# A change to a kernel

A Trainium2 kernel in Tile. Each change is traced through the code before it is run; then its result is given, and at the end why.

## The inputs

From the reference program:

~~~python
D_MODEL = 1024
BATCH = 1
SEQ = 512
DEPTH = 1
MEM_LEN = 256
RMS_EPS = 1e-6
SB_HEADS = 16
SB_HEAD_DIM = 64
SB_WIDTH = SB_HEADS * SB_HEAD_DIM
SB_BLOCK = 128
SSM_EXPAND = 2
SSM_INNER = SSM_EXPAND * D_MODEL
SSM_HEAD_DIM = 64
SSM_HEADS = SSM_INNER // SSM_HEAD_DIM
SSM_GROUPS = 4
SSM_STATE = 128
SSM_CONV = 4
SSM_CHUNK = 128
SSM_CONV_DIM = SSM_INNER + 2 * SSM_GROUPS * SSM_STATE
XA_HEADS = 4
XA_HEAD_DIM = D_MODEL // XA_HEADS
FFN_HIDDEN = ((8 * D_MODEL + 767) // 768) * 256
IN_SIZES = (SB_WIDTH, SB_WIDTH, SB_WIDTH, SSM_INNER, SSM_CONV_DIM, SSM_HEADS, D_MODEL, D_MODEL)
IN_WIDTH = 3 * SB_WIDTH + SSM_INNER + SSM_CONV_DIM + SSM_HEADS + 2 * D_MODEL
D_MIX = D_MODEL
ATT_HEADS = 8
ATT_KV_HEADS = 2
ATT_HEAD_DIM = 64
WINDOW = 128
ATT_BLOCK = 128
GLA_HEADS = 4
GLA_DK = 64
GLA_DV = 128
GLA_GATE_RANK = 16
GLA_TAU = 16.0
GLA_CHUNK = 64
PEER_HEADS = 8
PEER_QDIM = 256
N_KEYS = 128
N_EXPERTS = N_KEYS * N_KEYS
PEER_TOPK = 16
PEER_BLOCK = 128
NORM_EPS = 1e-6
def setup_inputs(seed=0):
    out = dict(first_inputs(seed))
    for name, value in second_inputs(seed + 1).items():
        if name != "x":
            out[name + "_2"] = value
    return out
def setup_inputs(seed=0):
    import zlib
    import numpy as np
    out = dict(_drawn_inputs(seed))
    spreads = {}
    factors = {'conv_b': 6.051,
     'g_ssm_norm': 4.271,
     'g_post_mix': 3.417,
     'g_pre_xa': 4.412,
     'g_mem': 2.973,
     'g_post_xa': 4.338,
     'g_pre_ffn': 4.05,
     'g_post_ffn': 5.765,
     'b_ada_2': 7.166,
     'norm1_w_2': 8.0,
     'attn_sinks_2': 35.856,
     'gla_gate_up_2': 2.737,
     'gla_gate_bias_2': 8.0,
     'gla_norm_w_2': 8.0,
     'norm2_w_2': 8.0,
     'peer_wq_2': 7.557,
     'peer_subkeys_2': 7.551,
     'peer_u_2': 8.0,
     'peer_v_2': 7.494,
     'final_norm_w_2': 7.352}
    for name, (base, spread) in spreads.items():
        noise = np.random.default_rng([zlib.crc32(name.encode()), seed]).standard_normal(out[name].shape)
        drawn = base * np.exp(spread * noise) if base else spread * noise
        out[name] = __import__('jax').numpy.asarray(drawn.astype(out[name].dtype))
    for name, factor in factors.items():
        out[name] = (out[name] * factor).astype(out[name].dtype)
    return out
~~~

## The kernel

This version passes the check below. Parts that the changes do not touch are left out, as marked.

~~~python
from contextlib import ExitStack
import numpy as np
import concourse.bass as bass
import concourse.tile as tile
from concourse import bacc, mybir
from concourse.bass_utils import run_bass_kernel_spmd
F32 = mybir.dt.float32
F32R = mybir.dt.float32r
BF = mybir.dt.bfloat16
I32 = mybir.dt.int32
U32 = mybir.dt.uint32
AF = mybir.ActivationFunctionType
OP = mybir.AluOpType
AX = mybir.AxisListType
PSUM = bass.MemoryType.PSUM
DRAM = bass.MemoryType.DRAM
S, D, T4 = 512, 1024, 4
EPS = 1e-6
NEG = -1e30
HID = 2816
NHID = HID // 128
TOPK = 16
NPK = 8
class Split:
    def __init__(self, hi, lo):
        self.hi, self.lo = hi, lo
    def __getitem__(self, idx):
        return Split(self.hi[idx], self.lo[idx])
class Kern:
    def __init__(self, tc, ctx, ins, out):
        self.tc, self.nc, self.I, self.out, self.pend, self.early = tc, tc.nc, ins, out, [], []
        pool = lambda **k: ctx.enter_context(tc.tile_pool(**k))
# ... lines 33 to 36 left out
        self.pa = pool(name="pa", bufs=4, space=PSUM)
        self.dp = pool(name="dram", bufs=1, space=DRAM)
        nc = self.nc
        self.ident = self.cp.tile([128, 128], F32, name="ident")
        self.negh = self.cp.tile([128, 1], F32, name="negh")
        nc.vector.memset(self.negh, -0.5)
    def big(self, pool):
        return Split(pool.tile([128, 8, 512], F32R, name="hi"), pool.tile([128, 8, 512], F32R, name="lo"))
    def open_norm(self, ctx, bufs=2):
        self.rows = ctx.enter_context(self.tc.tile_pool(name="rows", bufs=bufs, reuse_waits="tile"))
    def sub(self, out, a, b):
        self.nc.vector.tensor_tensor(out, a, b, op=OP.subtract)
    def mul(self, out, a, b):
        self.nc.vector.tensor_tensor(out, a, b, op=OP.mult)
    def add(self, out, a, b):
        self.nc.vector.tensor_tensor(out, a, b, op=OP.add)
    def stt(self, out, a, s, b, op0, op1):
        return self.nc.vector.scalar_tensor_tensor(out, a, s, b, op0=op0, op1=op1)
    def act(self, out, in_, f, **k):
        return self.nc.scalar.activation(out, in_, f, **k)
    def psum(self):
        return self.pa.tile([128, 512], F32, name="pa")
    def gsum(self):
        return self.pg.tile([128, 512], F32, name="pg")
    def row_dma(self, t, src, n, eng=None):
        (eng or self.nc.gpsimd).dma_start(t, bass.AP(tensor=src.tensor, offset=src.offset, ap=[[0, 128], [1, n]]))
    def row(self, name, eng=None):
        t = self.rows.tile([128, D], F32, name="row")
        self.row_dma(t, self.I[name], D, eng)
        return t
    def split_to(self, dst, src, scale=None):
        if scale is None:
            self.hi_last = self.act(dst.hi, src, AF.Copy)
            return self.nc.vector.tensor_tensor(dst.lo, src, dst.hi.bitcast(F32), op=OP.subtract)
        else:
            self.act(dst.hi, src, AF.Copy, scale=scale)
            self.stt(dst.lo, src, scale, dst.hi.bitcast(F32), OP.mult, OP.subtract)
    def wload(self, src, n=1024):
        s = self.wp.tile([128, 1024], F32, name="ws", bufs=4)
        self.nc.sync.dma_start(s[:, :n], src)
        return s[:, :n]
    def wsplit(self, s, pool=None, lo_pool=False, dst=None):
        pool = pool or self.wp
        n = s.shape[-1]
        if dst is not None:
            w = Split(*(t.rearrange("p a b -> p (a b)") for t in (dst.hi, dst.lo)))
        else:
            w = Split(pool.tile([128, 1024], F32R, name="wh")[:, :n], pool.tile([128, 1024], F32R, name="wl")[:, :n])
        self.split_last = self.act(w.hi, s, AF.Copy)
        eng = self.nc.gpsimd if lo_pool else self.nc.vector
        eng.tensor_tensor(w.lo, s, w.hi.bitcast(F32), op=OP.subtract)
        return w
    def weight(self, src, n=1024, pool=None, lo_pool=False):
        return self.wsplit(self.wload(src, n), pool, lo_pool)
    def mm3(self, ps, a, b, first, last):
        mm = self.nc.tensor.matmul
        mm(ps, a.hi, b.hi, start=first, stop=False)
        mm(ps, a.hi, b.lo, start=False, stop=False)
        mm(ps, a.lo, b.hi, start=False, stop=last)
    def tmode(self, ps, w, hT, m=128, nk=8, first=True, last=True):
        for k in range(nk):
            self.mm3(ps, w[:, k * m:(k + 1) * m], hT[:, k, :], first and k == 0, last and k == nk - 1)
    def staggered(self, ws, hT):
        pss = [self.gsum() for _ in ws]
        for h in range(2):
            for i, w in enumerate(ws):
                self.tmode(pss[i][:, h * 256:h * 256 + 256], w, hT[:, :, h * 256:h * 256 + 256])
                if i in (0, 1 if h else len(ws) - 1):
                    self.flush()
        return pss
    def nmode(self, ps, ws, hT, tt, k0=0, first=True, last=True):
        n = 2 * len(ws)
        for k in range(n):
            w = ws[k // 2][:, (k % 2) * 512:(k % 2 + 1) * 512]
            self.mm3(ps, hT[:, k0 + k, tt * 128:(tt + 1) * 128], w, first and k == 0, last and k == n - 1)
    def rstd(self, parts, n, pool=None):
        nc = self.nc
        ss = self.sm.tile([128, 4], F32, name="ss", bufs=6)
        for i, p in enumerate(parts):
            junk = (pool or self.rows).tile([128, p.shape[-1]], BF, name="junk", bufs=1)
            self.sq_last = self.act(junk, p, AF.Square, accum_out=ss[:, i:i + 1])
        if len(parts) == 2:
            nc.gpsimd.tensor_tensor(ss[:, 0:1], ss[:, 0:1], ss[:, 1:2], op=OP.add)
        nc.gpsimd.tensor_scalar(ss[:, 2:3], ss[:, 0:1], 1.0 / n, EPS, op0=OP.mult, op1=OP.add)
        self.pow_last = nc.gpsimd.tensor_tensor(ss[:, 3:4], ss[:, 2:3], self.negh, op=OP.pow)
        return ss[:, 3:4]
    def transpose_split(self, src, dst, tt, k0=0, nk=8):
        for h in range(0, nk, 4):
            p = self.psum()
            for j in range(4):
                self.nc.tensor.transpose(p[:, j * 128:(j + 1) * 128], src[:, (h + j) * 128:(h + j + 1) * 128], self.ident)
            self.tr_last = self.split_to(dst[:, k0 + h:k0 + h + 4, tt * 128:(tt + 1) * 128], p.rearrange("p (k t) -> p k t", k=4))
    def norm_rows(self, x, row, shift=None, keep=None):
        r = self.rstd([x], D)
        h = keep if keep is not None else self.rows.tile([128, D], F32, name="hn", bufs=2)
        self.stt_last = self.stt(h, x, r, row, OP.mult, OP.mult)
        if shift is not None:
            self.add(h, h, shift)
        return h
    def norm_T(self, x, row, dst, tt, shift=None, keep=None, wait=False):
        self.pend.append((self.norm_rows(x, row, shift, keep), dst, tt))
        if not wait:
            self.flush()
    def flush(self):
        if self.pend:
            self.transpose_split(*self.pend.pop(0))
    def post_norm(self, pss, row, x):
        r = self.rstd(pss, D)
        for i, p in enumerate(pss):
            sl = slice(i * 512, (i + 1) * 512)
            self.stt(p, p, r, row[:, sl], OP.mult, OP.mult)
            self.add(x[:, sl], x[:, sl], p)
    def log1p(self, pool, e, out, shape, tag):
        nc = self.nc
        s = pool.tile(shape, F32, name=tag + "s", bufs=1)
        q = pool.tile(shape, F32, name=tag + "q", bufs=1)
# ... lines 153 to 161 left out
def stick_breaking(K, hT, oT, wv, fill):
    tc, nc, I = K.tc, K.nc, K.I
    with ExitStack() as st:
        p1 = st.enter_context(tc.tile_pool(name="sb1", bufs=1, reuse_waits="tile"))
        p2 = st.enter_context(tc.tile_pool(name="sb2", bufs=2, reuse_waits="tile"))
        mask = p1.tile([128, 512], F32, name="sbm")
        strict = p1.tile([128, 128], F32, name="strict")
# ... lines 169 to 171 left out
        v = p1.tile([128, T4, 1024], F32, name="v")
        kls = []
        for i in range(2):
            kls.append(p1.tile([128, 2, 512], F32R, name=f"kl{i}"))
            nc.gpsimd.memset(kls[i].bitcast(F32), 0.0)
        Pt = []
        for i in range(3):
            t = p1.tile([128, 513], F32, name=f"P{i}")
# ... lines 180 to 189 left out
        def project(hp, nm):
            ps = K.gsum()
            K.tmode(ps, K.weight(I["w_" + nm][hp]), hT)
            t = p2.tile([128, 2, 512], F32R, name=nm + "2")
# ... lines 194 to 204 left out
        def weights(h):
# ... lines 206 to 209 left out
            for tb in range(4):
# ... lines 211 to 216 left out
                be = p2.tile([128, n], F32, name=f"be{tb}", bufs=3)
                om = p2.tile([128, 512], F32, name="om")
                K.act(om[:, lo:], pz[:, lo:], AF.Sigmoid, scale=-0.125)
                K.act(be, pz[:, lo:], AF.Sigmoid, scale=0.125)
                P = Pt[cnt % 3]
# ... lines 222 to 228 left out
        def turn(h, rows, scs):
            for sc in scs:
                pt = K.psum()
                for tb in range(sc, 4):
                    nc.tensor.transpose(pt[:, tb * 128:(tb + 1) * 128], rows[tb][:, sc * 128:(sc + 1) * 128], K.ident)
                w = wT[h, sc] = p2.tile([128, 512 - sc * 128], F32, name=f"wT{sc}")
                if sc % 2:
                    nc.vector.tensor_copy(w, pt[:, sc * 128:])
                else:
                    K.act(w, pt[:, sc * 128:], AF.Copy)
        def values(hp):
            po = K.gsum()
            for sc in range(4):
                for j in range(2):
                    h = 2 * hp + j
                    nc.tensor.matmul(po[half[j], sc * 128:], v[:, sc, h * 64:h * 64 + 64], wT.pop((h, sc)), start=(sc == 0), stop=(sc == 3))
            K.split_to(oT[:, hp, :], po)
# ... lines 246 to 261 left out
def ssd_steps(K, hT, p):
    tc, nc, I = K.tc, K.nc, K.I
    scr = K.dp.tile([32, 512], F32, name="scr_acs")
    scr2 = K.dp.tile([32, 4], F32, name="scr_cd")
    nat = p.tile([128, 4, 128], F32, name="nat")
    cd = p.tile([128, 32, 4], F32, name="cd")
    with tc.tile_pool(name="dtp", bufs=1, reuse_waits="tile") as pd:
        reset = pd.tile([32, 512], F32, name="reset")
        nc.gpsimd.dma_start(reset, I["reset"][:32])
        hv = pd.tile([32, 2], F32, name="hv")
        nc.gpsimd.dma_start(hv[:, 0:1], I["dt_bias"])
        nc.gpsimd.dma_start(hv[:, 1:2], I["a_log"])
        na = pd.tile([32, 1], F32, name="na")
# ... lines 275 to 279 left out
        xd = pd.tile([32, 512], F32, name="xd")
        ed = pd.tile([32, 512], F32, name="ed")
        stk = pd.tile([128, 512], F32, name="stk")
        K.act(xd, ps[:32], AF.Identity, bias=hv[:, 0:1])
        K.act(ed, xd, AF.Abs)
        K.act(ed, ed, AF.Exp, scale=-1.0)
        l1 = pd.tile([32, 512], F32, name="l1")
# ... lines 287 to 290 left out
        acs = pd.tile([32, 512], F32, name="acs")
# ... lines 292 to 308 left out
def ssd(K, hT, acc, steps, last, merge):
    scr, nat, cd = steps
    tc, nc, I = K.tc, K.nc, K.I
    with ExitStack() as st:
        p1 = st.enter_context(tc.tile_pool(name="sd1", bufs=1, reuse_waits="tile"))
        amask = p1.tile([128, 128], F32, name="amask")
        nc.gpsimd.dma_start(amask, I["ssd_mask"])
        cw = p1.tile([128, 24, 4], F32, name="cw")
        nc.gpsimd.dma_start(cw, I["conv_w"])
        cb = p1.tile([128, 24], F32, name="cb")
# ... lines 319 to 321 left out
        dskip = p1.tile([128, 32], F32, name="dskip")
        K.row_dma(dskip, I["d_skip"], 32)
        p2 = st.enter_context(tc.tile_pool(name="sd2", bufs=2, reuse_waits="tile"))
        def conv(w, f, out):
            ps = K.gsum()
            K.tmode(ps, w, hT)
            t = p2.tile([128, 512], F32, name="cv")
            K.act(t, ps, AF.Identity, scale=cw[:, f, 3:4], bias=cb[:, f:f + 1])
            for d in (1, 2, 3):
                K.stt(t[:, d:], ps[:, :512 - d], cw[:, f, 3 - d:4 - d], t[:, d:], OP.mult, OP.add)
            h = p2.tile([128, 512], F32, name="th")
            K.act(h, t, AF.Tanh)
            K.stt(out, h, 1.0, t, OP.add, OP.mult)
        def bc(ap, n):
            return ap[:, :, None].to_broadcast([128, ap.shape[1], n])
        v8 = lambda t: t.rearrange("p (e d) -> p e d", e=8)
        def front(g):
            d = {}
            d["BT"] = p2.tile([128, 512], F32, name="BT")
            d["CT"] = p2.tile([128, 512], F32, name="CT")
            d["xn"] = p2.tile([128, 4, 512], F32, name="xn")
            d["sz"] = p1.tile([128, 4, 512], F32, name="sz")
# ... lines 344 to 348 left out
            def turn(i):
                pt = K.psum()
                for c in range(4):
                    nc.tensor.transpose(pt[:, c * 128:(c + 1) * 128], xsT[i][:, c * 128:(c + 1) * 128], K.ident)
                K.act(d["xn"][:, :, i * 128:(i + 1) * 128], pt.rearrange("p (c f) -> p c f", c=4), AF.Copy)
            for i in range(4):
                xsT.append(p2.tile([128, 512], F32, name="xsT", bufs=3))
# ... lines 356 to 361 left out
            for tt in range(T4):
                ps = K.gsum()
                K.nmode(ps, ws, hT, tt)
                h = p2.tile([128, 512], F32, name="th")
# ... lines 366 to 370 left out
        def chunk(g, c, d, S0, yT, grow):
# ... lines 372 to 375 left out
            ab = p2.tile([128, 8, 128], F32, name="ab")
# ... lines 377 to 380 left out
            cbt = p2.tile([128, 256], F32, name="cbt")
            K.act(cbt[:, 128:], pc[:, 128:256], AF.Copy)
            K.mul(cbt[:, :128], pc[:, :128], amask)
            E = p2.tile([128, 8, 128], F32, name="E")
# ... lines 385 to 389 left out
            if c < 3:
                xw = p2.tile([128, 512], F32, name="xw", bufs=1)
# ... lines 392 to 394 left out
                S1 = p2.tile([128, 512], F32, name="St")
# ... lines 396 to 400 left out
            xc_ = p2.tile([128, 512], F32, name="xc")
# ... lines 402 to 405 left out
            if c > 0:
                pyo = K.psum()
                nc.tensor.matmul(pyo, CT[:, sl], S0, start=True, stop=True)
                ty = p2.tile([128, 512], F32, name="ty", bufs=1)
# ... lines 410 to 438 left out
        for g in range(4):
            nxt = front(g + 1) if g < 3 else last()
            dn = next(nxt)
            S0 = None
            yT = Split(p1.tile([128, 4, 512], F32R, name="yTh"), p1.tile([128, 4, 512], F32R, name="yTl"))
            grow = p2.tile([128, 512], F32, name="grow", bufs=1)
            K.row_dma(grow, I["g_ssm_norm"][g * 512:(g + 1) * 512], 512)
            for c in range(4):
                S0 = chunk(g, c, d, S0, yT, grow)
                next(nxt)
                K.transpose_split(d["xn"][:, c, :], yT, c, nk=4)
            branch(g, yT)
            d = dn
def nmode_pairs(K, name, nk, hT, pool, done, loads=lambda dh: None):
    ws, begun, K.early = [], [K.early] if K.early else [], []
    for dh in range(2):
# ... lines 455 to 457 left out
    def part(tt, dh):
        ps = K.gsum()
        K.nmode(ps, ws[dh], hT, tt)
        return ps
    ahead = [part(tt, 0) for tt in range(2)]
    for tt in range(T4):
        a = ahead[tt] if tt < 2 else part(tt, 0)
        if tt > 1:
            K.flush()
        done(tt, [a, part(tt, 1)])
def block1_mix(K, hT):
    tc, nc, I = K.tc, K.nc, K.I
    scr = K.dp.tile([8, 128, 512], F32, name="scr_br")
    with ExitStack() as st:
        with tc.tile_pool(name="b1x", bufs=4, reuse_waits="tile") as px, ExitStack() as sn:
            K.open_norm(sn)
            xs, wv = [], []
            def load_x(tt):
                xs.append(px.tile([128, 1024], F32, name="xt"))
                for i, eng in enumerate((nc.sync, nc.sync if tt else nc.scalar)):
                    eng.dma_start(xs[tt][:, i * 512:(i + 1) * 512], I["x"][tt * 128:(tt + 1) * 128, i * 512:(i + 1) * 512])
            load_x(0)
            nc.gpsimd.dma_start(K.ident, I["ident"])
            row = K.rows.tile([128, D], F32, name="row")
# ... lines 482 to 500 left out
        pst = st.enter_context(tc.tile_pool(name="b1s", bufs=1, reuse_waits="tile"))
        with tc.tile_pool(name="b1o", bufs=1, reuse_waits="tile") as po:
            oT = K.big(po)
            gates = {}
            def gate(m):
                pgt = K.gsum()
                K.tmode(pgt, K.weight(I["w_ga"][m]), hT)
                gates[m] = po.tile([128, 512], F32, name="gt", bufs=8)
                K.act(gates[m], pgt, AF.Tanh, scale=0.5)
            stick_breaking(K, hT, oT, wv, gate)
            steps = ssd_steps(K, hT, pst)
            for m in range(8):
                pb = K.gsum()
                K.tmode(pb, K.weight(I["w_br_att"][m]), oT)
                t = po.tile([128, 512], F32, name="am", bufs=2)
                K.stt(t, gates[m], 1.0, pb, OP.add, OP.mult)
                nc.scalar.dma_start(scr[m], t)
        def last():
            yield
            for m in range(8):
                pgt = K.gsum()
                K.tmode(pgt, K.weight(I["w_gs"][m]), hT)
                gates.append(pacc.tile([128, 512], F32, name="gs", bufs=8))
                K.act(gates[m], pgt, AF.Tanh, scale=0.5)
                t = pacc.tile([128, 512], F32, name="ga", bufs=1)
                nc.sync.dma_start(t, scr[m])
                K.stt(acc[:, m, :], gates[m], 1.0, acc[:, m, :], OP.add, OP.mult)
                K.add(acc[:, m, :], acc[:, m, :], t)
                if m % 2:
                    yield
        pacc = st.enter_context(tc.tile_pool(name="b1acc", bufs=1, reuse_waits="tile"))
        acc = pacc.tile([128, 8, 512], F32, name="acc")
        mT, gates = K.big(K.pA), []
        def merge(m, ps):
            K.stt(ps, gates[m], 1.0, ps, OP.add, OP.mult)
            K.add(acc[:, m, :], acc[:, m, :], ps)
            K.split_to(mT[:, m, :], acc[:, m, :], scale=0.5)
        ssd(K, hT, acc, steps, last, merge)
    return mT
def mem_norm(K, p, room):
    mT = Split(p.tile([128, 8, 256], F32R, name="mmh"), p.tile([128, 8, 256], F32R, name="mml"))
    row = K.row("g_mem")
    for t in range(2):
        x = room[:, t, :]
        K.nc.scalar.dma_start(x, K.I["mem"][t * 128:(t + 1) * 128, :])
        K.norm_T(x, row, mT, t, keep=x, wait=True)
    return mT
def mem_kv(K, mT, kT, v):
    I = K.I
# ... lines 550 to 553 left out
    for dh in range(2):
        pss = [K.gsum() for _ in range(2)]
        for k in range(4):
            w = K.weight(I["w_xv"][dh, k])
            for t in range(2):
                K.nmode(pss[t], [w], mT, t, k0=2 * k, first=k == 0, last=k == 3)
        for t in range(2):
            K.split_to(v[:, t, dh * 512:(dh + 1) * 512], pss[t])
def queries(K, p, hT):
    w = K.I["w_xq"]
    pss = K.staggered([K.weight(w[i]) for i in range(4)], hT)
    for h in range(4):
        q = Split(p.tile([128, 2, 512], F32R, name="xq"), K.rows.tile([128, 2, 512], F32R, name="hn", bufs=2))
# ... lines 567 to 574 left out
def cross_attention(K, p, pp, first, qs, kT, v, oT):
    nc = K.nc
    for h in range(4):
# ... lines 578 to 582 left out
        pT = Split(*(pp.tile([128, 2, 512], F32R, name="pT" + n) for n in "hl"))
        es = []
        for tt in range(T4):
# ... lines 586 to 590 left out
            s = p.tile([128, 4], F32, name="xs", bufs=4)
            nc.vector.tensor_reduce(s[:, 0:1], ps[:, :256], axis=AX.X, op=OP.max)
            nc.vector.tensor_scalar(s[:, 1:2], s[:, 0:1], -0.0625, None, op0=OP.mult)
            e = p.tile([128, 256], F32, name="xe", bufs=4)
# ... lines 595 to 608 left out
def swiglu(K, hT, side, last, done):
    tc, nc, I = K.tc, K.nc, K.I
    parts, k = [], 0
    for n in (6, 6, 5, 5):
        parts.append(list(range(k, k + n)))
        k += n
    with ExitStack() as st:
        wd = st.enter_context(tc.tile_pool(name="ffw", bufs=3, reuse_waits="tile"))
        act = K.big(K.pA)
        pa = st.enter_context(tc.tile_pool(name="ffa", bufs=1, reuse_waits="tile"))
        acc = pa.tile([128, T4, 1024], F32, name="facc")
        acts = {}
        def hidden(m, pss=None):
            if pss is None:
                pss = []
                for nm in ("w_gate", "w_up"):
                    pss.append(K.gsum())
                    K.tmode(pss[-1], K.weight(I[nm][m]), hT)
            pg_, pu = pss
            s = pa.tile([128, 512], F32, name="fs", bufs=2)
            K.act(s, pg_, AF.Silu)
            K.mul(s, s, pu)
            acts[m] = act[:, m % 8, :]
            K.split_to(acts[m], s)
            for _ in range(3):
                next(side, None)
        def down(i):
            ws = [K.weight(I["w_down"][m], pool=wd if n >= 3 else None) for n, m in enumerate(parts[i])]
            for tt in range(T4):
                pss = []
                for dh in range(2):
                    ps = K.psum()
                    cs = slice(dh * 512, (dh + 1) * 512)
                    for n, m in enumerate(parts[i]):
                        K.mm3(ps, acts[m][:, tt * 128:(tt + 1) * 128], ws[n][:, cs], n == 0, n == len(ws) - 1)
                    if i == 0:
                        K.act(acc[:, tt, cs], ps, AF.Copy)
                    else:
                        K.add(acc[:, tt, cs], acc[:, tt, cs], ps)
                if i == len(parts) - 1:
                    done(tt, [acc[:, tt, :]])
        first = K.staggered([K.weight(I[nm][m]) for m in range(2) for nm in ("w_gate", "w_up")], hT)
        for i, ms in enumerate(parts):
            for n, m in enumerate(ms):
                hidden(m, first[2 * m:2 * m + 2] if m < 2 else None)
                if n == 0 and i:
                    down(i - 1)
        last()
        down(len(parts) - 1)
def condition(K):
    K.silu_c = c = K.cp.tile([128, 3, 8], F32, name="c")
    one = K.cp.tile([128, 1], F32, name="one")
    K.nc.vector.memset(one, 1.0)
    K.ones = K.cp.tile([128, 1], F32R, name="ones")
    K.nc.vector.tensor_copy(K.ones, one)
    with K.tc.issue_after(K.hi_last.ins):
        K.nc.scalar.dma_start(c[:, 0, :], K.I["c"])
        K.act(c[:, 1, :], c[:, 0, :], AF.Silu)
def modulation(K):
    nc, I = K.nc, K.I
    K.scr_mod = scr = K.dp.tile([1, 6144], F32, name="scr_mod")
    c, ones = K.silu_c, K.ones
    hn = lambda: K.rows.tile([128, D], F32, name="hn", bufs=2)
    for s in range(6):
        a = hn()
        for k in range(8):
            w = K.wload(I["w_ada"][s, k])
            if k == 0:
                with K.tc.issue_after(K.tr_last.ins) if s == 0 else ExitStack():
                    nc.vector.tensor_scalar(a, w, c[:, 1, 0:1], None, op0=OP.mult)
            else:
                K.stt(a, w, c[:, 1, k:k + 1], a, OP.mult, OP.add)
            yield
        a = K.wsplit(a)
        b = hn()[0:1, :]
        nc.scalar.dma_start(b, I["b_ada"][s * D:(s + 1) * D][None, :])
        for i in range(2):
            ps = K.psum()
            sl = slice(i * 512, (i + 1) * 512)
            nc.tensor.matmul(ps[0:1, :], ones, a.hi[:, sl], start=True, stop=False)
            nc.tensor.matmul(ps[0:1, :], ones, a.lo[:, sl], start=False, stop=True)
            K.add(b[:, sl], b[:, sl], ps[0:1, :])
        if s in (1, 4):
            g = hn()[0:1, :]
            nc.scalar.dma_start(g, I["norm1_w" if s < 3 else "norm2_w"][None, :])
            K.stt(b, b, 1.0, g, OP.add, OP.mult)
        nc.scalar.dma_start(scr[:, s * D:(s + 1) * D], b)
        yield
def mod_row(K, i, pool=None):
    t = (pool or K.rows).tile([128, D], F32, name="row")
    K.row_dma(t, K.scr_mod[0, i * D:(i + 1) * D], D, K.nc.scalar)
    return t
def gla_gates(K, q, hT, b):
    nc, I = K.nc, K.I
    reset = q.tile([128, 512], F32, name="reset")
    nc.gpsimd.dma_start(reset, I["reset"])
    gu = q.tile([16, 256], F32, name="gu")
    nc.gpsimd.dma_start(gu, I["gate_up"])
    gb = q.tile([128, 2], F32, name="gb")
# ... lines 708 to 710 left out
    lr = q.tile([16, 512], F32, name="lr")
    K.act(lr, ps[:16], AF.Copy)
    x = q.tile([128, 2, 512], F32, name="x")
# ... lines 714 to 717 left out
    e = q.tile([128, 2, 512], F32, name="e")
    K.act(e, x, AF.Abs)
    K.act(e, e, AF.Exp, scale=-1.0)
    l = q.tile([128, 2, 512], F32, name="l")
# ... lines 722 to 726 left out
def window_attention(K, q, pq, qT, kT, vT, mixT):
    nc, I = K.nc, K.I
    mask = q.tile([128, 256], F32, name="wm")
    nc.gpsimd.dma_start(mask, I["win_mask"])
    sink = q.tile([128, 8], F32, name="sink")
# ... lines 732 to 735 left out
    v = pq.tile([128, 512], F32, name="av").rearrange("p (c f) -> p c f", c=4)
    K.act(v, pt.rearrange("p (c f) -> p c f", c=4), AF.Copy)
    for n in range(4):
        lo = 0 if n else 128
        nk = 256 - lo
        sc = q.tile([128, 8, 256], F32, name="sc")
# ... lines 742 to 750 left out
        s = q.tile([128, 5, 8], F32, name="st", bufs=2)
# ... lines 752 to 768 left out
        for sb in range(lo // 128, 2):
            pTs = []
            for kv in range(2):
# ... lines 772 to 774 left out
                pTs.append(q.tile([128, 512], F32, name="pT", bufs=4))
# ... lines 776 to 780 left out
def gla_scores(K, A, lm, zp, b, gq, gk):
    nc = K.nc
    def scores(l, r, c, put, s=(0, 128), t=(0, 128)):
        ls, rs = (slice(c * 128 + u[0], c * 128 + u[1]) for u in (s, t))
        pss = [K.psum()[:, :256].rearrange("p (i t) -> p i t", i=2)[slice(*s), :, slice(*t)] for _ in range(2)]
        for i in range(2):
            for j, ps in enumerate(pss):
                hp = slice(j * 64, j * 64 + 64)
                nc.tensor.matmul(ps[:, i, :], l[hp, i, ls], r[hp, i, rs], start=True, stop=True)
        for j, ps in enumerate(pss):
            put(A[c].rearrange("p (i j) t -> p j i t", j=2)[slice(*s), j, :, slice(*t)], ps)
    def level(li):
        w = 64 >> li
        Z = zp.tile([128, 2, 512], F32, name="Z", bufs=3)
        bl = lambda t: t.rearrange("p i (n w) -> p (i n) w", w=2 * w)
        bv, zv = bl(b), bl(Z)
        ref = bv[:, :, w - 1:w].to_broadcast([128, 512 // w, w])
        nc.gpsimd.tensor_tensor(zv[:, :, :w], ref, bv[:, :, :w], op=OP.subtract)
        nc.gpsimd.tensor_tensor(zv[:, :, w:], bv[:, :, w:], ref, op=OP.subtract)
        K.act(Z, Z, AF.Exp)
        nc.gpsimd.tensor_tensor(zv[:, :, :w], zv[:, :, :w], bl(gk)[:, :, :w], op=OP.mult)
        nc.gpsimd.tensor_tensor(zv[:, :, w:], zv[:, :, w:], bl(gq)[:, :, w:], op=OP.mult)
        return Z
    for c in range(4):
        scores(gk, gq, c, lambda o, ps: K.mul(o, ps, K.ident[:, None, :].to_broadcast([128, 2, 128])))
    Z = level(0)
    yield
    for li in range(7):
        nxt = level(li + 1) if li < 6 else None
        for c in range(4):
            if li == 0:
                scores(Z, Z, c, lambda o, ps: K.act(o, ps, AF.Copy), (0, 64), (64, 128))
            else:
                n = 128 - (64 >> li)
                scores(Z, Z, c, lambda o, ps: nc.vector.copy_predicated(o, lm[:n, li:li + 1, 128 - n:].to_broadcast([n, 2, n]), ps), (0, n), (128 - n, 128))
        Z = nxt
        yield
def gla_out(K, pw, pq, A, b, gq, gk, v, sg, mixT):
    nc = K.nc
    ke = pw.tile([128, 2, 512], F32, name="Z", bufs=3)
    bc = lambda t: t.rearrange("p i (c l) -> p (i c) l", c=4)
    K.sub(bc(ke), bc(b)[:, :, 127:128].to_broadcast([128, 8, 128]), bc(b))
    K.act(ke, ke, AF.Exp)
    K.mul(ke, ke, gk)
    eb = pw.tile([128, 2, 512], F32, name="Z", bufs=3)
# ... lines 826 to 828 left out
    for c, n in ((0, 2), (2, 1)):
# ... lines 830 to 832 left out
        t = pq.tile([128, 512], F32, name="ak" if c else "aq3")
        K.act(t[:, :n * 256], pk[:, :n * 256], AF.Copy)
        kn += [t[:, i * 256:(i + 1) * 256] for i in range(n)]
    for c in range(3):
        St.append(pq.tile([128, 2, 2, 128], F32, name=f"aq{c}"))
# ... lines 838 to 848 left out
    for c in range(4):
# ... lines 850 to 858 left out
        sq = pw.tile([128, 4, 128], F32, name="pT", bufs=4)
        pv = po.rearrange("p (h e) -> p h e", h=4)
        K.act(sq, pv, AF.Square)
        s = pw.tile([128, 2, 4], F32, name="gs", bufs=2)
# ... lines 863 to 867 left out
        if c:
            K.transpose_split(last, mixT, c - 1, k0=4, nk=4)
        yield
        last = sq.rearrange("p h e -> p (h e)")
    K.transpose_split(last, mixT, 3, k0=4, nk=4)
    yield
def block2_mix(K, p, hT, gv, mixT):
    tc, nc, I = K.tc, K.nc, K.I
    with ExitStack() as st:
        b = p.tile([128, 2, 512], F32, name="b")
        gq = p.tile([128, 2, 512], F32, name="gq")
        gk = p.tile([128, 2, 512], F32, name="gk")
        A = [p.tile([128, 4, 128], F32, name=f"A{c}") for c in range(4)]
        lm = p.tile([128, 7, 128], I32, name="lm")
        nc.gpsimd.dma_start(lm, I["gla_masks"])
        gw = p.tile([128, 128], F32, name="gw")
        K.row_dma(gw, I["gla_norm_w"], 128)
        nc.vector.tensor_scalar(gw, gw, 0.5, None, op0=OP.mult)
        with ExitStack() as sw:
            pq = sw.enter_context(tc.tile_pool(name="wap", bufs=1, reuse_waits="tile"))
            def proj(w, out, scale=1.0):
                ps = K.gsum()
                K.tmode(ps, K.weight(w), hT)
                K.act(out, ps, AF.Copy, scale=scale)
                return out
            aq = lambda n: pq.tile([128, 512], F32, name=n)
            with tc.tile_pool(name="glp", bufs=1, reuse_waits="tile") as pg_:
# ... lines 895 to 901 left out
            pw = sw.enter_context(tc.tile_pool(name="wsc", bufs=1, reuse_waits="tile"))
# ... lines 903 to 905 left out
            def gates(tt):
                ps = K.gsum()
                K.nmode(ps, ws, hT, tt)
                if tt % 2 == 0:
                    room.append(K.wp.tile([128, 1024], F32, name="ws", bufs=4).rearrange("p (c h e) -> p c h e", c=2, h=4))
                t = room[-1][:, tt % 2]
                ps = ps.rearrange("p (h e) -> p h e", h=4)
                K.act(t, ps, AF.Tanh, scale=0.5)
                K.stt(t, t, 1.0, ps, OP.add, OP.mult)
                K.mul(t, t, gw[:, None, :].to_broadcast([128, 4, 128]))
                sg.append(t)
# ... lines 917 to 928 left out
            for c in range(4):
                next(out)
                pss.append(K.gsum())
                K.nmode(pss[c], ws[c % 2], mixT, c // 2, last=False)
            ws[0].append(K.weight(I["w_out"][0, 2]))
            next(out)
    return ws, pss
NTOK = 384
TB = 32
GR = 5
NST = 84
PS = 2.2
PM = 0.95
SS = 1.54
GA = 3.0
RA = 0.9
EA = 30
MIX = "AADA"
GB = 0.93
LAST = 2
NE = 128
def top16(K, sc, tv, ti):
    nc = K.nc
    nc.vector.max(tv[:, 0:8], sc)
    nc.vector.max_index(ti[:, 0:8], tv[:, 0:8], sc)
    nc.vector.match_replace(sc, tv[:, 0:8], sc, -3e38)
    nc.vector.max(tv[:, 8:16], sc)
    nc.vector.max_index(ti[:, 8:16], tv[:, 8:16], sc)
class Peer:
    def __init__(self, K, x, hT, h3):
        self.K, self.x, self.hT, self.h3, self.gt, self.left, self.us, self.sels, self.sT = K, x, hT, h3, {}, None, {}, {}, {}
    def queries(self, p):
        K, nc, I = self.K, self.K.nc, self.K.I
        sk = p.tile([128, 16, 128], F32, name="sk", bufs=1)
# ... lines 963 to 965 left out
        for f in range(17):
            if f < 16:
# ... lines 968 to 972 left out
                q[f] = p.tile([128, 512], F32, name="pq")
# ... lines 974 to 980 left out
            sc = p.tile([128, T4, 128], F32, name="psc")
# ... lines 982 to 984 left out
    def gates(self, w, tt):
        K, nc = self.K, self.K.nc
        tv, ti, io = self.tv, self.ti, self.io
        cand = w.tile([128, 8, 128], F32, name="oh")[:, :, :80]
        v2 = tv[:, tt, :, :].rearrange("p (h z) k -> p h z k", z=2)
        pair = lambda o, a, b, sh: K.add(o, v2[:, :, 0, a].to_broadcast(sh), v2[:, :, 1, b].to_broadcast(sh))
        pair(cand[:, :, 0:16], slice(0, 1), slice(0, 16), [128, 8, 16])
        K.add(cand[:, :, 16:72].rearrange("p h (a b) -> p h a b", a=7), v2[:, :, 0, 1:8, None].to_broadcast([128, 8, 7, 8]), v2[:, :, 1, None, 0:8].to_broadcast([128, 8, 7, 8]))
        pair(cand[:, :, 72:80], slice(8, 16), slice(0, 1), [128, 8, 8])
        bv = w.tile([128, 8, TOPK], F32, name="bv")
        bp = w.tile([128, 8, TOPK], U32, name="bp")
        tif = w.tile([128, 16, TOPK], F32, name="tif")
# ... lines 997 to 1001 left out
        pos = w.tile([128, 4, 8, TOPK], U32, name="pos")
# ... lines 1003 to 1012 left out
        sel = w.tile([128, 3, 128], F32, name="sel", bufs=2)
        for z in range(2):
            t = tif.rearrange("p (h z) k -> p z h k", z=2)[:, z, :, None, :]
            T = w.tile([128, 8, 128], F32, name="oh").rearrange("p h (k j) -> p h k j", j=8)
            K.act(T, t[:, :, :, 0:8].to_broadcast([128, 8, TOPK, 8]), AF.Copy)
            yield
            for i, n in ((3, 8), (2, 4), (1, 2), (0, 1)):
                bits = w.tile([128, 8, TOPK], U32, name="bits", bufs=2)
# ... lines 1021 to 1029 left out
        s = w.tile([128, 2, 8], F32, name="gsum")
# ... lines 1031 to 1035 left out
    def choose(self, w):
        K, nc = self.K, self.K.nc
        yield from self.gates(w, 3)
        sel = self.sels.pop(3)
        f = w.tile([128, 4, 128], F32, name="pos")
# ... lines 1041 to 1048 left out
    def turn(self, w, tt):
        K = self.K
        pt = K.psum()
        for i in range(3):
            K.nc.tensor.transpose(pt[:, i * 128:(i + 1) * 128], self.sels[tt][:, i, :], K.ident)
        self.sT[tt] = w.tile([128, 3, 128], F32, name="sT", bufs=2)
        K.act(self.sT[tt], pt[:, :384].rearrange("p (i t) -> p i t", i=3), AF.Copy)
    def matrix(self, w, n):
        K, nc = self.K, self.K.nc
        tt, t0 = divmod(4 * n, 128)
        sT, cs = self.sT[tt], range(t0, t0 + 4)
        o1 = w.tile([128, 4, 128], F32, name="o1", bufs=4)
        o2 = w.tile([128, 4, 128], F32, name="o2", bufs=4)
# ... lines 1062 to 1075 left out
        if t0 == 0:
            self.G = K.pA.tile([128, 128, TB], F32, name="G", tag="lo" if block % 2 else "hi")
# ... lines 1078 to 1081 left out
    def gather(self, p):
        K, nc, I = self.K, self.K.nc, self.K.I
        rows = []
        def load():
            z, k = divmod(len(rows), 128)
            if z < 2:
                r = p.tile([128, D], F32, name="gr", bufs=GR)
                table = I["u_rows"] if z == 0 else I["peer_v"].rearrange("b a d -> (b a) d")
                nc.gpsimd.indirect_dma_start(out=r, out_offset=None, in_=table, in_offset=bass.IndirectOffsetOnAxis(ap=self.idx[:, z, k:k + 1], axis=0))
                rows.append(r)
            elif len(rows) < 258:
                rows.append(p.tile([128, D], F32, name="gr", bufs=GR))
                K.row_dma(rows[-1], I["final_norm_w"] if len(rows) > 257 else K.scr_mod[0, 5 * D:6 * D], D, nc.sync)
# ... lines 1095 to 1100 left out
        hid = p.tile([128, 128], F32, name="hid3", bufs=1)
# ... lines 1102 to 1113 left out
    def load_u(self, e):
        if e < NE and e not in self.us:
            self.us[e] = self.K.wload(self.K.I["peer_u"][e])
    def split_u(self, e):
        if e < NE and not isinstance(self.us[e], Split):
            self.us[e] = self.K.wsplit(self.us[e])
    def up(self, e):
        ps = self.K.gsum()
        self.K.tmode(ps[:, :NTOK], self.us.pop(e), self.hT[:, :, :NTOK])
        return ps
    def active(self, p, ps):
        t = p.tile([128, NTOK], F32, name="hid", bufs=4)
        self.K.act(t, ps[:, :NTOK], AF.Gelu)
        return t
    def gates_in(self, p, e, bufs=2):
        g = e // 4
        if g not in self.gt:
            self.gt[g] = p.tile([128, NTOK // TB, 4, TB], F32, name="gt", bufs=bufs)
            self.K.nc.sync.dma_start(self.gt[g], self.scr_g[:, :, 4 * g:4 * g + 4, :].rearrange("c p b t -> p c b t"))
    def gate(self, p, e, t):
        K = self.K
        v = lambda a: a.rearrange("p (c t) -> p c t", t=TB)
        K.mul(v(t), v(t), self.gt[e // 4][:, :, e % 4, :])
        a = Split(p.tile([128, NTOK], F32R, name="ah", bufs=6), p.tile([128, NTOK], F32R, name="al", bufs=6))
        K.split_to(a, t)
        return a
    def down(self, es, hs, vs, first=False, last=False):
        for tt in range(3):
            for dh in range(2):
                for i in range(len(es)):
                    self.K.mm3(self.acc[tt][dh], hs[i][:, tt * 128:(tt + 1) * 128], vs[i][:, dh * 512:(dh + 1) * 512], first and i == 0, last and i == len(es) - 1)
            if last:
                self.finish(tt, self.acc[tt])
    def finish(self, tt, parts, y=None):
        K = self.K
        y = self.pe.tile([128, D], F32, name="gr", bufs=GR) if y is None else y
        n = D // len(parts)
        for i, a in enumerate(parts):
            sl = slice(i * n, (i + 1) * n)
            K.mul(y[:, sl], a, self.grow[:, sl])
            K.add(y[:, sl], y[:, sl], self.x[:, tt, sl])
            if i + 1 == len(parts):
                self.store()
        r = K.rstd([y[:, i * n:(i + 1) * n] for i in range(len(parts))], D, self.pe)
        self.left = tt, y, r
    def store(self, parts=1):
        if self.left:
            tt, y, r = self.left
            n = D // parts
            for i in range(parts):
                sl = slice(i * n, (i + 1) * n)
                self.K.stt(y[:, sl], y[:, sl], r, self.frow[:, sl], OP.mult, OP.mult)
                (self.K.nc.scalar if i else self.K.nc.sync).dma_start(self.K.out[tt * 128:(tt + 1) * 128, sl], y[:, sl])
    def run(self):
        K, x = self.K, self.x
        tc, nc, I = K.tc, K.nc, K.I
        scr_h = K.dp.tile([NST, 128, NTOK], F32, name="scr_h")
        self.scr_g = K.dp.tile([NTOK // TB, 128, 128, TB], F32, name="scr_g")
        with ExitStack() as st:
            pk = st.enter_context(tc.tile_pool(name="pek", bufs=1, reuse_waits="tile"))
            self.io = pk.tile([128, 128], F32, name="io")
            nc.scalar.dma_start(self.io, I["iota"])
            self.acc3 = pk.tile([128, D], F32, name="acc3")
            self.idx = pk.tile([128, 2, 128], I32, name="idx")
            self.g3 = pk.tile([128, 128], F32, name="g3")
            self.dot = pk.tile([128, 128], F32, name="dot")
            pu = st.enter_context(tc.tile_pool(name="peu", bufs=3, reuse_waits="tile"))
            self.pe = pg_ = st.enter_context(tc.tile_pool(name="peg", bufs=1, reuse_waits="tile"))
            gat, done, self.known, early = self.gather(pg_), 0, False, 0
            pf = st.enter_context(tc.tile_pool(name="pef", bufs=1, reuse_waits="tile"))
            with ExitStack() as sg:
                pt = sg.enter_context(tc.tile_pool(name="pet", bufs=1, reuse_waits="tile"))
                self.tv = pt.tile([128, T4, 16, TOPK], F32, name="tv")
                self.ti = pt.tile([128, T4, 16, TOPK], U32, name="ti")
                with tc.tile_pool(name="peq", bufs=2, reuse_waits="tile") as p:
                    self.queries(p)
                w = sg.enter_context(tc.tile_pool(name="gtw", bufs=1, reuse_waits="tile"))
# ... lines 1191 to 1209 left out
                with tc.manual_schedule():
                    for e in range(first, NST):
# ... lines 1212 to 1228 left out
                        early += RA * (e >= EA)
                        while done < int(early):
                            next(gat)
                            done += 1
                        ready += PM
                        while ready >= 1:
# ... lines 1235 to 1244 left out
            pv = st.enter_context(tc.tile_pool(name="pev", bufs=3, reuse_waits="tile"))
            ring = K.big(K.pA)
            self.acc = [[K.psum(), K.psum()], [K.psum(), K.psum()], [K.gsum(), K.gsum()]]
            jobs = list(range(NST, NE)) + list(range(NST))
            nup, n = NE - NST, NE
            with tc.manual_schedule():
                loads, downs = {}, []
                def load(i):
                    if i < n:
                        e = jobs[i]
                        if i < nup:
                            self.load_u(e)
                        else:
                            loads[e, "h"] = pu.tile([128, NTOK], F32, name="hid", bufs=4)
                            nc.sync.dma_start(loads[e, "h"], scr_h[e])
                        if i > 1:
                            self.gates_in(pv, e)
                def load_v(i):
                    if i < n and (jobs[i], "v") not in loads:
                        loads[jobs[i], "v"] = K.wload(I["peer_v"][jobs[i]])
                def split_u(i):
                    if i < nup:
                        self.split_u(jobs[i])
# ... lines 1268 to 1274 left out
                for i, e in enumerate(jobs):
# ... lines 1276 to 1281 left out
                    want = early + (i + 1) * GA if i < nup else early + nup * GA + (i + 1 - nup) * GB
                    while done < min(257, int(want)):
                        next(gat, None)
                        done += 1
                    v = K.wsplit(loads[e, "v"], dst=ring[:, i % 4 * 2:i % 4 * 2 + 2, :] if i < nup else None)
                    h = self.gate(pv, e, t)
# ... lines 1288 to 1294 left out
                for _ in gat:
                    pass
                self.down(*downs[0], last=True)
                self.store(2)
def build(tc, ins, out):
    with ExitStack() as ctx:
        K = Kern(tc, ctx, ins, out)
        nc, I = K.nc, K.I
        K.pA = ctx.enter_context(tc.tile_pool(name="bufA", bufs=1, side="right"))
        mT = block1_mix(K, K.big(K.pA))
        xp = ctx.enter_context(tc.tile_pool(name="xres", bufs=1, side="right", reuse_waits="tile"))
        x = xp.tile([128, T4, 1024], F32, name="x")
        K.pB = ctx.enter_context(tc.tile_pool(name="bufB", bufs=1, reuse_waits="tile"))
        with ExitStack() as sn:
            K.open_norm(sn)
            with ExitStack() as sl, ExitStack() as sr:
                pm = sr.enter_context(tc.tile_pool(name="memT", bufs=1, side="right", reuse_waits="tile"))
                hT = K.big(K.pB)
                rows = []
                def loads(dh):
                    rows.append(K.row("g_pre_xa" if dh else "g_post_mix", eng=nc.scalar))
                    for tt in (2 * dh, 2 * dh + 1):
                        nc.scalar.dma_start(x[:, tt, :], I["x"][tt * 128:(tt + 1) * 128, :])
                def done(tt, pss):
                    K.post_norm(pss, rows[0], x[:, tt, :])
                    K.norm_T(x[:, tt, :], rows[1], hT, tt, wait=True)
                with tc.tile_pool(name="b1w", bufs=4, reuse_waits="tile") as wp2:
                    nmode_pairs(K, "w_mix_out", 8, mT, wp2, done, loads)
                p = sl.enter_context(tc.tile_pool(name="xap", bufs=2, reuse_waits="tile"))
                qs = queries(K, p, hT)
                pkv = sl.enter_context(tc.tile_pool(name="kv", bufs=1, reuse_waits="tile"))
                mmT = mem_norm(K, pm, pkv.tile([128, 2, 1024], F32, name="kT"))
                first = [next(qs), next(qs)]
                kT = pkv.tile([128, 8, 256], F32R, name="kT")
                kT = [Split(kT[:, 4 * i:4 * i + 4], K.rows.tile([128, 4, 256], F32R, name="row")) for i in range(2)]
                v = Split(*(pkv.tile([128, 2, 1024], F32R, name="v" + n) for n in "hl"))
                mem_kv(K, mmT, kT, v)
                oT = K.big(K.pA)
                sr.close()
                pp = sl.enter_context(tc.tile_pool(name="xpt", bufs=2, side="right", reuse_waits="tile"))
                cross_attention(K, p, pp, first, qs, kT, v, oT)
                sl.close()
                condition(K)
                rows2 = K.row("g_post_xa"), K.row("g_pre_ffn")
                hT2 = K.big(K.pB)
                def done(tt, pss):
                    K.post_norm(pss, rows2[0], x[:, tt, :])
                    K.norm_T(x[:, tt, :], rows2[1], hT2, tt, wait=True)
                with tc.tile_pool(name="xaw", bufs=4, reuse_waits="tile") as wp2:
                    nmode_pairs(K, "w_xo", 8, oT, wp2, done)
            row4 = K.row("g_post_ffn")
            def done(tt, parts):
                r = K.rstd(parts, D)
                K.stt(parts[0], parts[0], r, row4, OP.mult, OP.mult)
                K.add(x[:, tt, :], x[:, tt, :], parts[0])
                K.norm_T(x[:, tt, :], nxt[1], nxt[0], tt, shift=nxt[2], keep=parts[0], wait=True)
                if tt > 1:
                    K.flush()
            pr = sn.enter_context(tc.tile_pool(name="row3", bufs=1, reuse_waits="tile"))
            nxt = []
            swiglu(K, hT2, modulation(K), lambda: nxt.extend((K.big(K.pB), mod_row(K, 1), mod_row(K, 0, pr))), done)
            hT = nxt[0]
        with tc.tile_pool(name="b2p", bufs=1, reuse_waits="tile") as p:
            gv = p.tile([128, T4, 512], F32, name="gv")
            ws = [K.weight(K.I["w_gv"][0, k]) for k in range(4)]
            for tt in range(T4):
                ps = K.gsum()
                K.nmode(ps, ws, hT, tt)
                K.act(gv[:, tt, :], ps, AF.Copy)
                if tt:
                    K.flush()
            mixT = K.big(K.pA)
            ws, begun = block2_mix(K, p, hT, gv, mixT)
        with ExitStack() as sn:
            K.open_norm(sn, 3)
            gate, scale, shift = mod_row(K, 2), mod_row(K, 4), mod_row(K, 3)
            hT = K.big(K.pB)
            h3 = ctx.enter_context(tc.tile_pool(name="h3", bufs=1, side="right", reuse_waits="tile")).tile([128, D], F32, name="h3")
            def add(tt, pss):
                for i, ps in enumerate(pss):
                    sl = slice(i * 512, (i + 1) * 512)
                    K.mul(ps, ps, gate[:, sl])
                    K.add(x[:, tt, sl], x[:, tt, sl], ps)
                K.norm_T(x[:, tt, :], scale, hT, tt, shift=shift, keep=h3 if tt == 3 else None, wait=True)
            with tc.tile_pool(name="b2w", bufs=4, reuse_waits="tile") as wp2:
                for dh in range(2):
                    ws[dh] += [K.weight(I["w_out"][dh, k], pool=wp2) for k in range(len(ws[dh]), 4)]
                for tt in range(T4):
                    pss = begun[2 * tt:2 * tt + 2] or [K.gsum() for _ in range(2)]
                    for dh in range(2):
                        k0 = 4 if tt < 2 else 0
                        K.nmode(pss[dh], ws[dh][k0 // 2:], mixT, tt, k0=k0, first=tt > 1)
                        if dh == 0 and tt > 1:
                            K.flush()
                    add(tt, pss)
        Peer(K, x, hT, h3).run()
def _tpan(w):
    k, n = w.shape
    return w.reshape(k // 128, 128, n // 128, 128).transpose(2, 1, 0, 3).reshape(n // 128, 128, k)
def _npan(w):
    k, n = w.shape
    return w.reshape(k // 256, 2, 128, n // 512, 512).transpose(3, 0, 2, 1, 4).reshape(n // 512, k // 256, 128, 1024)
def consts():
    i = np.arange(128)
    f = lambda m: np.ascontiguousarray(m).astype(np.float32)
    c = {"ident": f(np.eye(128)), "strict": f(i[None, :] < i[:, None])}
    c["sb_mask"] = f(np.concatenate([np.zeros((128, 384)), i[None, :] >= i[:, None]], 1))
# ... lines 1402 to 1412 left out
def layout(inp):
# ... lines 1414 to 1445 left out
    o["w_gq"], o["w_gk"] = _tpan(w[:, 768:1024]), _tpan(w[:, 1024:1280])
    o["w_gv"], o["w_gg"] = _npan(w[:, 1280:1792]), _npan(w[:, 1792:2304])
    o["w_glr"] = w[:, 2304:].reshape(8, 128, 16).transpose(1, 0, 2).reshape(128, 128)
    o["gate_up"] = a["gla_gate_up_2"][0]
# ... lines 1450 to 1461 left out
def kernel(**inputs):
    arrays = layout(inputs)
    nc = bacc.Bacc("TRN2", target_bir_lowering=False, num_devices=1, dynamic_dma_scratch_size=2048)
    ins, feed = {}, {}
    for n, v in arrays.items():
        feed[f"in_{n}"] = v
        ins[n] = nc.dram_tensor(f"in_{n}", v.shape, mybir.dt.from_np(v.dtype), kind="ExternalInput").ap()
    out = nc.dram_tensor("out", (S, D), F32, kind="ExternalOutput").ap()
    with tile.TileContext(nc) as tc:
        build(tc, ins, out)
    r = run_bass_kernel_spmd(nc, [feed], core_ids=[0])
    return r.results[0]["out"].reshape(1, S, D)
~~~

## The check

Each version is built for the chip and then run in the instruction-level simulator with its race detector on. The run must end, and the outputs must be finite and agree with the reference within bounds. A version can fail by a data race, a semaphore race, a deadlock, NaN or inf, wrong values, a read of memory that it has not written, or a refusal by the build. The simulator fills memory that was never written with NaN and refuses most reads of bytes that still belong to an earlier tile. Tile gives a tile its slot at its first write; tiles of one tag take their slots in the order in which the code first writes them, while other ready work may be reordered; a deadlock over slots is found when the kernel is built.

## Change 1, to the kernel above

~~~diff
--- before.py
+++ after.py
@@ -1351,12 +1351,15 @@
                 if tt > 1:
                     K.flush()
             pr = sn.enter_context(tc.tile_pool(name="row3", bufs=1, reuse_waits="tile"))
-            nxt = []
-            swiglu(K, hT2, modulation(K), lambda: nxt.extend((K.big(K.pB), mod_row(K, 1), mod_row(K, 0, pr))), done)
+            nxt, wgv = [], []
+            def last():
+                nxt.extend((K.big(K.pB), mod_row(K, 1), mod_row(K, 0, pr)))
+                wgv.extend(K.weight(I["w_gv"][0, k]) for k in range(2))
+            swiglu(K, hT2, modulation(K), last, done)
             hT = nxt[0]
         with tc.tile_pool(name="b2p", bufs=1, reuse_waits="tile") as p:
             gv = p.tile([128, T4, 512], F32, name="gv")
-            ws = [K.weight(K.I["w_gv"][0, k]) for k in range(4)]
+            ws = wgv + [K.weight(I["w_gv"][0, k]) for k in (2, 3)]
             for tt in range(T4):
                 ps = K.gsum()
                 K.nmode(ps, ws, hT, tt)
~~~

### Trace

1. Hunk, line by line.
 - `nxt, wgv = [], []` adds a Python list.
 - The lambda becomes `def last()`. It makes the same tiles in the same order (`K.big(K.pB)`, then two `mod_row`), then `K.weight(I["w_gv"][0, k])` for k=0,1. That touches `K.wp` tags "ws" (bufs=4), "wh" and "wl", the sync queue, ScalarE and VectorE.
 - `ws = wgv + [... for k in (2, 3)]` leaves two loads at the old place. No PSUM tile, shape or pool is added.

2. Names and indices. `build` binds `nc, I = K.nc, K.I` first, and `swiglu` calls `last()` with no arguments. The list is panels 0,1 then 2,3, the order `nmode` consumes through `ws[k // 2]`. With four panels, n=8 and k runs 0..7. The same `w_gv` blocks therefore meet the same `hT[:, k]`, and the values do not change.

3. What is live when `last()` runs? `swiglu` ends with `last()` and then `down(len(parts) - 1)`. All 22 `hidden` calls precede it. The side generator has 6×9 = 54 yields and receives 66 `next` calls, so modulation, including its `wsplit(a)`, has already been emitted. After `last()`, `down(3)` takes panels for `parts[3]`, five of them: `pool=wd if n >= 3 else None` puts n=0,1,2 in `K.wp` and n=3,4 in `wd` (bufs=3).

4. Slot count for "wh"/"wl". First writes in code order are gv0, gv1, d0, d1, d2, gv2, gv3. gv0 and gv1 stay live until `K.nmode(ps, ws, hT, 3)`. d0..d2 stay live through tt=3 of `down(3)`, so five slots are held together. With only four, d2 would wait on gv0, gv0 on the gv matmuls, and those on the `hT` that `down(3)`'s `done` produces: a cycle. The question is whether `K.wp` has five.

5. The creation of `wp` falls in the left-out part of `__init__`, so its depth must come from printed uses. `staggered` with four weights suggests at least four. The end of `block2_mix` says more. `K.nmode(pss[c], ws[c % 2], mixT, c // 2, last=False)` covers k=0..3, because `build` resumes at `k0 = 4` with `ws[dh][k0 // 2:]`; each list therefore holds two panels. Then `ws[0].append(K.weight(I["w_out"][0, 2]))` adds one from `K.wp`. `build` fills up from `wp2` only from `len(ws[dh])`, and tt=2,3 read all panels from k0=0.

6. So five w_out panels are live together across that point. Pool b2p and pools inside `block2_mix` have closed by then, so the first four likely sit in a longer-lived pool; `K.wp` is the natural one, although their creating line is left out. The fifth is certainly in `K.wp`. This points to at least five slots, and it agrees with "ws" being given `bufs=4` explicitly, apart from the default.

7. With five slots, middle trip: gv0 and gv1 take slots freed as panels of earlier `hidden` calls finish on TensorE; those matmuls wait on nothing later. d0..d2 take the other three. In `down(3)`, `done` runs `rstd`, `stt`, `add` and `norm_T`; `flush` uses `K.psum()` and the identity. None requests a wp slot, so `down(3)` completes with all five held.

8. gv2 and gv3 then need slots while gv0 and gv1 are still live. Must gv2 take the oldest slot, gv0's? Slots are taken from a free pool at first write, not by fixed rotation. d0..d2 are free after the last `mm3` of `down(3)`, so gv2 and gv3 get two of those three.

9. The "ws" staging tag. Each staged panel is read only by its two split instructions and then released. Seven panels pass through four slots in order; the sync DMA for d2 waits at most for gv0's split, whose own slot comes from earlier hidden work. No cycle forms.

10. Ordering and stale data. The gv0 and gv1 tiles are in `K.wp`, opened for the whole kernel, so closing `sn`, row3 and ffw does not touch them. Their writes are one DMA, an ACT copy and a vector subtract; TensorE reads them later through tile objects, with tracked waits. The operands are the same SBUF forms as before. `K.hi_last` and `K.tr_last` are not set by `wsplit`; `split_last` is, and gv3 remains its last setter here. Its readers are left out.

11. Space and PSUM: no new tag or depth, so no growth.

12. Weighing: the riskiest access is d2's first write with gv0 and gv1 held. It closes if `K.wp` is five deep, which the `ws[0].append(...)` line strongly implies. The remaining risk is a slot deadlock if that depth is four. The forecast is a pass.

Verdict before the run: it passes the check (chance of passing: 80 in 100).

### Result

The version passed the check. It also gave the right result on a Trainium2 chip.

## Why change 1 passed

A near version deadlocked:

~~~text
DeadlockException: Deadlock detected!
Tile wh_10523 (needed by I-10525, InstActivation from kernel.py::56) is waiting for a slot of tag 'wh' (without tag= or offset=, a tile's tag is its name) of pool 'w' (bufs=5); all of that tag's slots are held by wh_10493, wh_10499, wh_10505, wh_10511, wh_10517.
Tile ws_11028 (needed by I-11029, InstDMACopy from kernel.py::76) is waiting for a slot of tag 'ws' (without tag= or offset=, a tile's tag is its name) of pool 'w' (bufs=4); all of that tag's slots are held by ws_10521, ws_10767, ws_10932, ws_10996.
[cut]
~~~

From that version to this one:

~~~diff
--- before.py
+++ after.py
@@ -1355,10 +1355,10 @@
             def last():
                 nxt.extend((K.big(K.pB), mod_row(K, 1), mod_row(K, 0, pr)))
-                wgv.extend(K.weight(I["w_gv"][0, k]) for k in range(3))
+                wgv.extend(K.weight(I["w_gv"][0, k]) for k in range(2))
             swiglu(K, hT2, modulation(K), last, done)
             hT = nxt[0]
         with tc.tile_pool(name="b2p", bufs=1, reuse_waits="tile") as p:
             gv = p.tile([128, T4, 512], F32, name="gv")
-            ws = wgv + [K.weight(I["w_gv"][0, 3])]
+            ws = wgv + [K.weight(I["w_gv"][0, k]) for k in (2, 3)]
             for tt in range(T4):
                 ps = K.gsum()
~~~

The tightest place is tag "wh" (and "wl") of pool 'w', which the near version's message gives as `bufs=5`. `last()` runs before `down(len(parts) - 1)`, so panels made there take their slots first and stay live until `K.nmode(ps, ws, hT, tt)`, whose `hT` is `nxt[0]`, built from rows that only the `done` calls inside that `down` normalize (`done` flushes only at `tt > 1`, so the last two row blocks are transposed by the flushes in the `w_gv` loop). `parts[3]` has five panels; `pool=wd if n >= 3 else None` puts three in pool 'w', all live until `down` reaches its last `tt`. The line that keeps it right is `for k in range(2)`: 2 + 3 = 5 slots.

With `range(3)` the need is 3 + 3 = 6. The message shows one "wh" tile waiting while five tiles hold every slot; likely these are the third `w_down` panel behind three `w_gv` and two `w_down` panels, since the message does not name the weights. The early panels wait for `hT`, `hT` waits for `down`, and `down` waits for a slot. The "ws" wait likely follows from the staged panel that cannot be split.

The deciding rule, first write in code order per tag with a fixed slot count, comes from the check's text; the depth comes from the message. This version also gave the right result on the chip.

The trace in hindsight. Steps 4 to 7 decided it: two `w_gv` panels plus three `w_down` panels need five slots. Step 5 said the depth lay in left-out lines; step 6 inferred "at least five slots" partly from an unseen creating line, and the message confirms `bufs=5`. Its counts recheck: 6×9 = 54 yields, 22×3 = 66 `next` calls.

One step has a false count: step 9, "Seven panels pass through four slots in order". `wload` always takes its "ws" tile from `self.wp`, whatever pool `weight` is given, so the two `w_down` panels that are split into `wd` are staged there too, and nine panels pass. Its conclusion stands, since each staged panel is still released by its own split.

Step 8's free-pool reading is not separately tested by the message; the pass settles only that the build finds no cycle.

To carry over. When weight loads are hoisted ahead of work that their consumer depends on, add the hoisted live tiles to those which that work holds at once in the same tag, and compare the sum with the tag's bufs.
